# A change to a kernel

A Trainium2 kernel in raw Bass. Each change is traced through the code before it is run; then its result is given, and at the end why.

## The inputs

From the reference program:

~~~python
D_MODEL = 1024
BATCH = 1
SEQ = 512
DEPTH = 1
DEC_BATCH = 1
DEC_SEQ = 512
PAST_LEN = 128
GRID_W = 64
POOL_WINDOWS = (2, 4, 8, 16)
POOL_GROUP = 128
POOL_WIDTH = POOL_GROUP * len(POOL_WINDOWS)
N_HEADS = 8
N_KV_HEADS = 2
HEAD_DIM = 64
Q_WIDTH = N_HEADS * HEAD_DIM
KV_WIDTH = N_KV_HEADS * HEAD_DIM
ROPE_THETA = 10000.0
Q_BLOCK = 128
IN_WIDTH = POOL_WIDTH + Q_WIDTH + 2 * KV_WIDTH + 2 * D_MODEL
N_KEYS = 128
N_EXPERTS = N_KEYS * N_KEYS
PEER_HEADS = 8
PEER_QDIM = 256
PEER_HALF = PEER_QDIM // 2
PEER_TOPK = 16
TOKEN_CHUNK = 128
EPS = 1e-6
kernel_name = "hybrid_pool_gqa_peer_encoder"
_drawn_inputs = setup_inputs
def setup_inputs(seed: int = 0) -> dict:
    key = jax.random.key(seed)
    ks = jax.random.split(key, 17)
    f32 = jnp.float32
    nrm = lambda k, shape: jax.random.normal(k, shape, f32)
    return {
        "x_prompt": nrm(ks[0], (BATCH, SEQ, D_MODEL)),
        "x_sample": nrm(ks[1], (DEC_BATCH, DEC_SEQ, D_MODEL)),
        "g_mix": 1.0 + 0.05 * nrm(ks[2], (DEPTH, D_MODEL)),
        "w_in": nrm(ks[3], (DEPTH, D_MODEL, IN_WIDTH)) * D_MODEL ** -0.5,
        "pool_w": nrm(ks[4], (DEPTH, len(POOL_WINDOWS), POOL_GROUP, POOL_GROUP)) * POOL_GROUP ** -0.5,
        "pool_scale": 1.0 + 0.1 * nrm(ks[5], (DEPTH, POOL_WIDTH)),
        "q_norm": 1.0 + 0.05 * nrm(ks[6], (DEPTH, HEAD_DIM)),
        "k_norm": 1.0 + 0.05 * nrm(ks[7], (DEPTH, HEAD_DIM)),
        "w_pool_out": nrm(ks[8], (DEPTH, POOL_WIDTH, D_MODEL)) * POOL_WIDTH ** -0.5,
        "w_attn_out": nrm(ks[9], (DEPTH, Q_WIDTH, D_MODEL)) * Q_WIDTH ** -0.5,
        "w_out": nrm(ks[10], (DEPTH, D_MODEL, D_MODEL)) * D_MODEL ** -0.5,
        "g_ffn": 1.0 + 0.05 * nrm(ks[11], (DEPTH, D_MODEL)),
        "w_query": nrm(ks[12], (DEPTH, D_MODEL, PEER_HEADS * PEER_QDIM)) * D_MODEL ** -0.5,
        "sub_keys": nrm(ks[13], (DEPTH, PEER_HEADS, 2, N_KEYS, PEER_HALF)) * PEER_HALF ** -0.5,
        "expert_u": nrm(ks[14], (DEPTH, N_EXPERTS, D_MODEL)) * D_MODEL ** -0.5,
        "expert_v": nrm(ks[15], (DEPTH, N_EXPERTS, D_MODEL)) * 0.25,
        "g_final": 1.0 + 0.05 * nrm(ks[16], (D_MODEL,)),
    }
def setup_inputs(seed=0):
    import zlib
    import numpy as np
    out = dict(_drawn_inputs(seed))
    spreads = {}
    factors = {'q_norm': 8.0, 'k_norm': 8.0}
    for name, (base, spread) in spreads.items():
        noise = np.random.default_rng([zlib.crc32(name.encode()), seed]).standard_normal(out[name].shape)
        drawn = base * np.exp(spread * noise) if base else spread * noise
        out[name] = __import__('jax').numpy.asarray(drawn.astype(out[name].dtype))
    for name, factor in factors.items():
        out[name] = (out[name] * factor).astype(out[name].dtype)
    return out
~~~

## The kernel

This version passes the check below. Parts that the changes do not touch are left out, as marked.

~~~python
from contextlib import ExitStack
import concourse.bass as bass
from concourse import mybir
ALU = mybir.AluOpType
ACT = mybir.ActivationFunctionType
AX = mybir.AxisListType
F32 = mybir.dt.float32
U32 = mybir.dt.uint32
P = 128
BATCHES = 2
T = 512
D = 1024
TT = T // P
KD = D // P
WINDOWS = (2, 4, 8, 16)
GROUPS = len(WINDOWS)
HEADS, KV_HEADS, HD = 8, 2, 64
# ... lines 18 to 23 left out
PEER_HEADS, N_KEYS, TOPK = 8, 128, 16
# ... lines 25 to 42 left out
FIRST_RING = 8
SLOTS = PEER_HEADS * TOPK
# ... lines 45 to 50 left out
EARLY = 2
MERGED = ((0, 0), (0, 1), (0, 2), (0, 3), (1, 3), (1, 0), (1, 1), (1, 2))
FINISHED = ((0, 0), (0, 1), (1, 0), (1, 1), (1, 2), (0, 2), (0, 3), (1, 3))
ORDER = [(what, k, s) for what, k in (("u", 0), ("v", 0), ("u", 1), ("v", 1)) for s in range(SLOTS)]
ORDER += [(what, k, s) for what in "uv" for k in range(EARLY, len(GATHERED)) for s in range(SLOTS)]
ROW = {key: n for n, key in enumerate(ORDER)}
LATER_SLOTS = (8, 9, 10, 11, 0, 1, 2, 3, 4, 5, 6, 7)
SLOT_OF = [n % FIRST_RING if n < SLOTS else LATER_SLOTS[(n - SLOTS) % RING] for n in range(len(ORDER))]
TURN_OF = [SLOT_OF[:n].count(SLOT_OF[n]) for n in range(len(ORDER))]
DOTS_AT = (0, SLOTS, 2 * SLOTS, 3 * SLOTS, 0)
# ... lines 61 to 71 left out
QUARTERS = 4
QUAD_ROWS = P // QUARTERS
QUADS = SLOTS // QUARTERS
SUM_BUFS = 4
SUM_W = 2 * QUAD_ROWS - 1
SEGMENTS = (
    (0, {**{("p", c, tp): 1 for c in range(2) for tp in range(2)}, ("pooled",): 2, ("mixed",): 2,
         **{("gate_pool", d): 2 for d in range(KD)}, **{("pool_out", d): 1 for d in range(KD)}}),
# ... lines 80 to 82 left out
_done, _all = [0] * EARLY, 0
# ... lines 84 to 91 left out
assert _done == [QUADS] * EARLY
ROWS_FIRST = 10
LATE_ROWS = (len(GATHERED) - EARLY) * 2 * SLOTS
# ... lines 95 to 98 left out
PARTS_SENT = {0: PEER_HEADS // PIECE - 1, EARLY: 2}
MERGE_AT = {1: (2, PARTS_SENT[EARLY] * PIECE), 9: (3, 0), 26: (4, 0)}
# ... lines 101 to 115 left out
def jobs_of(g):
# ... lines 117 to 133 left out
    for d in range(KD):
        yield (g, "pool_out", d), (g, "pool_out", d // 4)
# ... lines 136 to 152 left out
    for c in range(KD // 2):
        for d in (2 * c, 2 * c + 1):
            yield (g, "gate_attn", d), (g, "gate_attn", c)
        for d in (2 * c, 2 * c + 1):
            yield (g, "attn_out", d), (g, "attn_out", d // 4)
# ... lines 158 to 197 left out
def encoder_kernel(nc, x_prompt, x_sample, w_in, pool_w, w_pool_out, w_attn_out, w_out, w_query,
# ... lines 199 to 202 left out
    with ctx:
# ... lines 204 to 217 left out
        ring = sb("ring", [P, FIRST_RING, D])
# ... lines 219 to 228 left out
        idx = sb("idx", [P, BATCHES, TT * SLOTS], U32)
        gate = sb("gate", [P, BATCHES, TT, SLOTS])
        dots = sb("dots", [P, TT * SLOTS])
# ... lines 232 to 295 left out
        parts = consts[:, 4 * TOKENS_EACH * P:4 * TOKENS_EACH * P + 2 * SLOTS].rearrange("p (a n) -> p a n", a=2)
        chosen_j = consts[:, 4 * TOKENS_EACH * P + 2 * SLOTS:4 * TOKENS_EACH * P + (2 + len(DENSE)) * SLOTS].rearrange(
# ... lines 298 to 300 left out
        def ring_row(n):
            slot = SLOT_OF[n]
            return ring[:, slot, :] if slot < FIRST_RING else spare[slot - FIRST_RING]
        h2_late = (h2[:, 0, :], h2[:, 1, :], h2[:, 0, :], h2[:, 1, :], consts[:, 0:D])
        def x1_last(b, t):
            return h2[:, t - EARLY, :] if b == 0 and t >= EARLY else x1s[b][:, t, :]
        x1_dram = nc.dram_tensor("x1_late", (P, EARLY * D), F32, kind="Internal").ap()
        h2t_dram = nc.dram_tensor("h2_late", (P, KD, EARLY * P), F32, kind="Internal").ap()
        def negated(d):
            at0 = (2 * SLOTS, 3 * SLOTS, 0)[d]
            return dots[:, at0:at0 + SLOTS]
# ... lines 312 to 314 left out
        ids_f = idx_f[:, 1, EARLY, :]
        def turned_ids(k):
            return idx[:, 1, k * SLOTS:(k + 1) * SLOTS]
# ... lines 318 to 380 left out
        def all_used(eng, key):
            last = {}
            for s in range(SLOTS):
# ... lines 384 to 388 left out
        def _(sp):
# ... lines 390 to 406 left out
            for g in range(len(GROUP_OF)):
                for n, chunk in enumerate(chunk_order(g)):
# ... lines 409 to 417 left out
                    elif name == "pool_out":
                        src = w_pool_out[:, c * 512:(c + 1) * 512].rearrange("(g p) n -> p g n", p=P)
                        dst = dst.rearrange("p (g n) -> p g n", g=GROUPS)
                    elif name == "attn_out":
# ... lines 422 to 478 left out
            for j in range(COL_SLOTS, N_KEYS):
# ... lines 480 to 484 left out
                if j == X1_BACK_AT:
                    sp.wait_ge(x1_spilled, 16)
                    all_used(sp, ("u", len(GATHERED) - 1))
                    sp.dma_start(h2[:, 0:EARLY, :].rearrange("p a d -> p (a d)"), x1_dram).then_inc(x1_back, 16)
                load_column(j)
        FIRST_ALL, CONSTS_ALL = 2 * 16, 7 * 16
        def chunk_landed(eng, chunk):
            m = CHUNKS.index(chunk)
            count = 0
            for n in range(m % WSLOTS, m + 1, WSLOTS):
                count += 2 if CHUNKS[n][1] == "attn_out" else 1
# ... lines 496 to 498 left out
        def _(pe):
# ... lines 500 to 530 left out
            def sum_rows(*key):
# ... lines 532 to 537 left out
                for r in quads:
                    rows = [ROW["v", k, QUARTERS * r + q] for q in range(QUARTERS)]
                    for n in rows:
                        landed(pe, n)
                    pe.wait_ge(sum_w_ready, SUM_BASE[part] + r - SUM_FIRST[part] + 1)
                    for half in range(2):
                        for q, n in enumerate(rows):
# ... lines 545 to 556 left out
            def turn_weights(g, k):
                pe.wait_ge(weighed, k + 1)
                bank = fill(g, "wT", k)
                done(nc.tensor.transpose(bank[:, 0:P], dots[:, DOTS_AT[k]:DOTS_AT[k] + SLOTS], ident[:]), g, "wT", k)
# ... lines 561 to 632 left out
            def attention(g):
# ... lines 634 to 636 left out
                def scores(m):
# ... lines 638 to 643 left out
                    for half in range(KV_HEADS):
                        rows = slice(half * HD, (half + 1) * HD)
                        ins = nc.tensor.matmul(pair[half][:], qTs[g][rows, j, (t - t0) * P:(t - t0 + 1) * P],
                                               kTs[b][rows, :], start=True, stop=True)
# ... lines 648 to 672 left out
            for g, (b, tiles) in enumerate(GROUP_OF):
# ... lines 674 to 685 left out
                for d in range(KD):
                    feature_major((g, "pool_out", d), (g, "pool_out", d // 4), mixedTs[b], d % 4 * P, GROUPS)
                    if g == FIRST_GROUP[1]:
                        sum_rows("pool_out", d)
# ... lines 690 to 700 left out
                for c in range(KD // 2):
# ... lines 702 to 706 left out
                    for d in (2 * c, 2 * c + 1):
                        feature_major((g, "attn_out", d), (g, "attn_out", d // 4), attnT, d % 4 * P, PAIRS)
# ... lines 709 to 791 left out
        def _(act):
# ... lines 793 to 822 left out
            def weigh_until(part, last):
                k = SEGMENTS[part][0]
                last = min(last, SUM_LAST[part] + 1)
                for r in range(prepared[part], last):
# ... lines 827 to 832 left out
                    w = dots[:, DOTS_AT[k]:DOTS_AT[k] + SLOTS].rearrange("p (q r) -> p q r", q=QUARTERS)
# ... lines 834 to 881 left out
            def pool_gates(g):
# ... lines 883 to 886 left out
                if g == FIRST_GROUP[1]:
                    for d in range(KD):
                        filled(act, g, "pool_out", d)
                        weigh_sums("pool_out", d)
# ... lines 891 to 978 left out
            def take_weights(k):
                move(dots[:, DOTS_AT[k]:DOTS_AT[k] + SLOTS], (LAST_GROUP[1], "wT", k), view=lambda bank: bank[:, 0:SLOTS])
# ... lines 981 to 985 left out
            def gelu(k):
                all_used(act, ("u", k))
                d = dots[:, DOTS_AT[k]:DOTS_AT[k] + SLOTS]
# ... lines 989 to 1035 left out
            def finish(n):
# ... lines 1037 to 1039 left out
                else:
                    k = GATHERED.index((b, t))
                    if k < EARLY:
# ... lines 1043 to 1101 left out
        def _(pool):
            for n, (what, k, s) in enumerate(ORDER):
                b, t = GATHERED[k]
                turned = what == "v" and k < EARLY
# ... lines 1106 to 1114 left out
                ids = turned_ids(k)[:, token:token + 1] if turned else idx[:, b, t * SLOTS + s:t * SLOTS + s + 1]
                if n == SLOTS:
# ... lines 1117 to 1125 left out
        def _(dve):
# ... lines 1127 to 1138 left out
            dotted = [0]
            def dot(count):
                for d in range(dotted[0], dotted[0] + count):
                    k, s = divmod(d, SLOTS)
                    n = ROW["u", k, s]
                    landed(dve, n)
                    row = ring_row(n)
                    nc.vector.tensor_tensor_reduce(row, row, h2_late[k], 1.0, 0.0, ALU.mult, ALU.add,
                                                   dots[:, DOTS_AT[k] + s:DOTS_AT[k] + s + 1]).then_inc(
                                                       slot_used[SLOT_OF[n]], 1)
                dotted[0] += count
            added = [EARLY * SLOTS]
            def add(count):
                for d in range(added[0], added[0] + count):
                    k, s = divmod(d, SLOTS)
# ... lines 1154 to 1163 left out
            def rows(count):
                dots_left = min(count, len(GATHERED) * SLOTS - dotted[0])
                dot(dots_left)
# ... lines 1167 to 1173 left out
            def square_heads(b, rows=0):
                if b == 0:
                    dve.wait_ge(consts_loaded, CONSTS_ALL)
                for t in range(TT):
# ... lines 1178 to 1181 left out
                    dot(rows)
                    qk = qkv[b][:, t, 0:Q_W + KV_W]
                    link(nc.vector.tensor_tensor(rope1, qk, qk, ALU.mult))
                    link(nc.vector.tensor_reduce(head_stat[:, t, :], rope1.rearrange("p (h d) -> p h d", d=HD),
                                                 AX.X, ALU.add))
                dve.sem_inc(head_sq_ready, 1)
            def rotate(b, rows=0):
                dve.wait_ge(head_std_ready, b + 1)
                link(nc.vector.reciprocal(head_stat[:], head_stat[:]))
                for t in range(TT):
                    dot(rows)
                    heads = qkv[b][:, t, 0:Q_W + KV_W].rearrange("p (h d) -> p h d", d=HD)
                    r1, r2 = (r.rearrange("p (h d) -> p h d", d=HD) for r in (rope1, rope2))
                    link(nc.vector.tensor_tensor(r1, heads, head_stat[:, t, :].unsqueeze(2).to_broadcast(
                        [P, QK_HEADS, HD]), ALU.mult))
                    step(nc.vector.tensor_tensor(heads[:, 0:HEADS, :], r1[:, 0:HEADS, :],
                                                 qk_norm_sb[:, 0:1, :].to_broadcast([P, HEADS, HD]), ALU.mult))
                    link(nc.vector.tensor_tensor(heads[:, HEADS:, :], r1[:, HEADS:, :],
                                                 qk_norm_sb[:, 1:2, :].to_broadcast([P, KV_HEADS, HD]), ALU.mult))
                    step(nc.vector.tensor_tensor(r1, heads, rope[:, t, 0:1, :].to_broadcast([P, QK_HEADS, HD]),
                                                 ALU.mult))
                    for q in range(2):
                        src = heads.rearrange("p h (a q d) -> p h a q d", a=2, q=2)[:, :, :, 1 - q, :]
                        dst = r2.rearrange("p h (a q d) -> p h a q d", a=2, q=2)[:, :, :, q, :]
                        sin = rope[:, t, 1:2, :].rearrange("p o (a q d) -> p o a q d", a=2, q=2)[:, :, :, q, :]
                        step(nc.vector.tensor_tensor(dst, src, sin.to_broadcast([P, QK_HEADS, 2, HD // 4]), ALU.mult))
                    sync()
                    pairs = qkv[b][:, t, 0:Q_W].rearrange("p (j a d) -> p a j d", j=PAIRS, d=HD)
                    for half in range(KV_HEADS):
                        hs = slice(half * PAIRS, (half + 1) * PAIRS)
                        step(nc.vector.tensor_tensor(pairs[:, half], r1[:, hs, :], r2[:, hs, :], ALU.add))
                    link(nc.vector.tensor_tensor(heads[:, HEADS:, :], r1[:, HEADS:, :], r2[:, HEADS:, :], ALU.add))
                    dve.sem_inc(roped, 1)
            def pool_out(g, rows=0):
                cols = token_cols(g)
                merged = mergeds[GROUP_OF[g][0]]
                for d in range(KD):
                    dot(rows)
                    bank = filled(dve, g, "pool_out", d)
                    nc.vector.tensor_tensor(merged[:, d, cols], merged[:, d, cols],
                                            bank[:, 0:cols.stop - cols.start],
                                            ALU.mult).then_inc(frees(g, "pool_out", d), 1)
            def row_max(g, i):
                bank = filled(dve, g, "s", i)
                if i >= 4:
                    dve.wait_ge(exp_ready, STEPS_BEFORE[g] + i - 3)
                nc.vector.tensor_reduce(neg_max[:, i % 4:i % 4 + 1], bank[:], AX.X, ALU.max,
                                        negate=True).then_inc(max_ready, 1)
            def invert_sum(g, i):
                dve.wait_ge(exp_ready, STEPS_BEFORE[g] + i + 1)
                total = prob_sum[:, i % 4:i % 4 + 1]
                nc.vector.reciprocal(total, total).then_inc(frees(g, "s", i), 1)
                if g == 0:
                    moved(dve, g, "s", i)
                    nc.vector.tensor_scalar(probs[0][:, i % 4, :], probs[0][:, i % 4, :], total,
                                            None, ALU.mult).then_inc(probs_ready, 1)
            def attention(g, rows=0):
                n = len(attention_steps(g))
                row_max(g, 0)
                row_max(g, 1)
                for i in range(0, n, 2):
                    invert_sum(g, i)
                    invert_sum(g, i + 1)
                    if i == 0 and g:
                        softmax(g - 1)
                    dot(rows)
                    if i + 2 < n:
                        row_max(g, i + 2)
                        row_max(g, i + 3)
                    dot(rows)
            def attn_out_step(g, d):
                cols = token_cols(g)
                merged = mergeds[GROUP_OF[g][0]]
                moved(dve, g, "gate_attn", d)
                bank = filled(dve, g, "attn_out", d)
                a = gate_attn[:, d % 2, cols]
                nc.vector.tensor_tensor(a, a, bank[:, 0:cols.stop - cols.start],
                                        ALU.mult).then_inc(frees(g, "attn_out", d), 1)
                moved(dve, g, "attn_out", d)
                nc.vector.tensor_tensor(merged[:, d, cols], merged[:, d, cols], a, ALU.add).then_inc(merged_ready, 1)
            def attn_out(g, rows=0):
# ... lines 1263 to 1270 stand in the diff
            def turn_ids(g, k):
                bank = filled(dve, g, "ids", k)
                nc.vector.tensor_copy(turned_ids(k), bank[:, 0:SLOTS]).then_inc(frees(g, "ids", k), 1)
                moved(dve, g, "ids", k)
                dve.sem_inc(ids_turned, 1)
            def out_steps(g):
                b = GROUP_OF[g][0]
                dve.wait_ge(res_loaded, 16 * (g + 1))
                for c in range(D // CHUNK):
                    for tp in tile_pairs(g):
                        bank = filled(dve, g, "out", c, tp)
                        x = x1s[b][:, tp[0]:tp[-1] + 1, c * CHUNK:(c + 1) * CHUNK]
                        nc.vector.tensor_tensor(x, x, bank[:, 0:len(tp) * CHUNK].rearrange("p (t n) -> p t n", n=CHUNK),
                                                ALU.add).then_inc(frees(g, "out", c, tp), 1)
                        if (c, tp) != (D // CHUNK - 1, tile_pairs(g)[-1]):
                            yield
            def out(g, rows=0):
                for _ in out_steps(g):
                    dot(rows)
            def norm2(g):
                b, tiles = GROUP_OF[g]
                if g == 0:
                    dve.wait_ge(g_loaded, 16)
                st = stat[:, 1, tiles[0]:tiles[-1] + 1]
                dve.wait_ge(squared, D // CHUNK * TILES_BEFORE[g + 1])
                nc.vector.tensor_reduce(st, square_sum[:, tiles[0]:tiles[-1] + 1, :], AX.X,
                                        ALU.add).then_inc(squares_added, 1)
                dve.wait_ge(std2_ready, g + 1)
                link(nc.vector.reciprocal(st, st))
                for half, ready in enumerate((h2_half, h2_ready)):
                    cols = slice(half * D // 2, (half + 1) * D // 2)
                    for t in tiles:
                        nc.vector.scalar_tensor_tensor(out=h2_to_turn(b, t)[:, cols], in0=x1s[b][:, t, cols],
                                                       scalar=stat[:, 1, t:t + 1], in1=g_row[:, cols], op0=ALU.mult,
                                                       op1=ALU.mult).then_inc(ready, 1)
            def norm2_again(k):
                b, t = GATHERED[k]
                if k == len(GATHERED) - 1:
                    filled(dve, LAST_GROUP[1], "w", W_JOBS - 2)
                    filled(dve, LAST_GROUP[1], "w", W_JOBS - 1)
                nc.vector.scalar_tensor_tensor(out=h2_late[k], in0=x1s[b][:, t, :], scalar=stat[:, 1, t:t + 1],
                                               in1=g_row[:], op0=ALU.mult, op1=ALU.mult).then_inc(h2_ready, 1)
                dve.wait_ge(h2_ready, TILES_BEFORE[-1] + AGAIN.index(k) + 1)
            def top_halves(g, hp, only=None):
                moved(dve, g, "keys", hp)
                s = score[:, hp % 4]
                of_group = GROUP_OF[g][1]
                tiles = [(of_group.index(t), t) for t in only or of_group]
                ns = {n: step(nc.vector.max(best[:, t, hp, 0:8], s[:, n, :])) for n, t in tiles}
                for n, t in tiles:
                    after(ns[n])
                    ns[n] = step(nc.vector.max_index(best_at[:, t, hp, 0:8], best[:, t, hp, 0:8], s[:, n, :]))
                for n, t in tiles:
                    after(ns[n])
                    ns[n] = step(nc.vector.match_replace(s[:, n, :], best[:, t, hp, 0:8], s[:, n, :], LOWEST))
                for n, t in tiles:
                    after(ns[n])
                    ns[n] = step(nc.vector.max(best[:, t, hp, 8:16], s[:, n, :]))
                for n, t in tiles:
                    after(ns[n])
                    ins = nc.vector.max_index(best_at[:, t, hp, 8:16], best[:, t, hp, 8:16], s[:, n, :])
                if only == (TT - 1,):
                    step(ins)
                else:
                    ins.then_inc(halves_done, 1)
            def candidates(out, first, second, count):
                for a, rows, cols, off in CAND_RUNS:
                    dst = out[:, :, off:off + rows * cols]
                    left, right = first[:, :, a:a + rows], second[:, :, 0:cols]
                    if cols == 1:
                        right = right.to_broadcast([P, count, rows])
                    elif rows == 1:
                        left = left.to_broadcast([P, count, cols])
                    else:
                        dst = dst.rearrange("p h (a b) -> p h a b", b=cols)
                        left = left.unsqueeze(3).to_broadcast([P, count, rows, cols])
                        right = right.unsqueeze(2).to_broadcast([P, count, rows, cols])
                    step(nc.vector.tensor_tensor(dst, left, right, ALU.add))
            def merge_steps(b, t, first=0, last=PEER_HEADS, fine=False):
                g = next(n for n, (bb, tiles) in enumerate(GROUP_OF) if bb == b and t in tiles)
# ... lines 1351 to 1411 left out
                ins = nc.vector.tensor_copy(
                    idx[:, b, t * SLOTS:(t + 1) * SLOTS].rearrange("p (h k) -> p h k", k=TOPK)[:, heads], found[:, heads])
                if whole:
                    ins.then_inc(idx_ready, 1)
                elif (b, t) in (GATHERED[0], GATHERED[EARLY]):
# ... lines 1417 to 1419 left out
                if whole and (b, t) in GATHERED[:EARLY]:
                    dve.wait_ge(idx_ready, MERGED.index((b, t)) + 1)
                    nc.vector.tensor_copy(ids_f, idx[:, b, t * SLOTS:(t + 1) * SLOTS]).then_inc(ids_copied, 1)
# ... lines 1423 to 1454 left out
            def column():
                j = columns[0]
                weigh_column()
                rows(ROWS_BY[j] - (ROWS_BY[j - 1] if j else ROWS_FIRST))
                if j in AGAIN_AT:
                    norm2_again(AGAIN_AT[j])
                if j in SOFTMAX_AT:
                    softmax(MERGED.index(GATHERED[SOFTMAX_AT[j]]))
                if j in WEIGH_AT:
                    weigh(WEIGH_AT[j])
                if j - 1 in FINISH_AT:
                    finish(FINISH_AT[j - 1])
            def weigh(k):
                b, t = GATHERED[k]
                dve.wait_ge(gelu_ready, k + 1)
                d = dots[:, DOTS_AT[k]:DOTS_AT[k] + SLOTS]
                nc.vector.tensor_tensor(d, d, gate[:, b, t, :], ALU.mult).then_inc(weighed, 1)
                dve.wait_ge(weighed, k + 1)
            def add_sums(part):
                k = SEGMENTS[part][0]
                b, t = GATHERED[k]
                for q in range(QUARTERS):
                    used(dve, ROW["v", k, QUARTERS * SUM_LAST[part] + q])
                for half in range(2):
                    x = x1s[b][:, t, half * 512:(half + 1) * 512]
                    n = step(nc.vector.tensor_tensor(x, x, sums[half], ALU.add))
                after(n)
                dve.sem_inc(sums_added, 1)
            def split_ids(d):
                b, t = DENSE[d]
                if d:
                    filled(dve, LAST_GROUP[1], "chosen", d - 1)
                ids = idx[:, b, t * SLOTS:(t + 1) * SLOTS]
                part_u = chosen_j[:, d, :].bitcast(U32)
                for a, (op, imm) in enumerate(((ALU.logical_shift_right, 7), (ALU.bitwise_and, N_KEYS - 1))):
                    link(nc.vector.tensor_scalar(part_u, ids, imm, None, op))
                    link(nc.vector.tensor_copy(parts[:, a, :], part_u))
                dve.sem_inc(parts_ready, 1)
            def one_hots(n):
                d, first = n // JOBS_PER_TILE, n % JOBS_PER_TILE * TOKENS_EACH
                if first == 0:
                    moved(dve, LAST_GROUP[1], "chosen", d)
                if n >= 2:
                    filled(dve, LAST_GROUP[1], "w", n - 2)
                i, j, w = chosen(d)
                at1 = n % 2 * TOKENS_EACH
                step(nc.vector.tensor_tensor(one_hot_i[:, at1:at1 + TOKENS_EACH, :],
                                             iota[:].unsqueeze(1).to_broadcast([P, TOKENS_EACH, N_KEYS]),
                                             i[:, first:first + TOKENS_EACH].unsqueeze(2).to_broadcast(
                                                 [P, TOKENS_EACH, N_KEYS]), ALU.is_equal))
                for r in range(by_vector(n)):
                    col = slice(first + r, first + r + 1)
                    last = step(nc.vector.tensor_scalar(one_hot_j[:, at1 + r, :], iota[:], j[:, col], w[:, col],
                                                        ALU.is_equal, ALU.mult))
                after(last)
                dve.sem_inc(one_hot_ready, 1)
            def add_dense():
                dve.wait_ge(x1_back, 16)
                for d, (b, t) in enumerate(DENSE):
                    if d < len(DENSE) - 1:
                        dve.wait_ge(tile_done, d + 1)
                    else:
                        dve.wait_ge(col_added, N_KEYS)
                    for n in range(2):
                        x = x1_last(b, t)[:, n * 512:(n + 1) * 512]
                        last = step(nc.vector.tensor_tensor(x, x, dense_out[2 * d + n][:], ALU.add))
                    after(last)
                    dve.sem_inc(dense_added, 1)
            def finish(n):
                b, t = FINISHED[n]
                dve.wait_ge(g_loaded, 32)
                dve.wait_ge(std3_ready, n + 1)
                st = last_stat[:, n:n + 1]
                link(nc.vector.reciprocal(st, st))
                nc.vector.scalar_tensor_tensor(out=x1_last(b, t), in0=x1_last(b, t), scalar=st,
                                               in1=g_row[:], op0=ALU.mult, op1=ALU.mult).then_inc(y_ready, 1)
            step(nc.vector.memset(eps[:], EPS))
            norm1(0)
            square_heads(0)
            rotate(0)
            pool_out(0)
            attention(0)
            attn_out(0)
            out(0)
            norm2(0)
            for hp in range(HALVES):
# ... lines 1541 to 1547 stand in the diff
            dot(4)
            out(1, 3)
            norm2(1)
            dot(4)
            for hp in range(HALVES):
                top_halves(1, hp)
                dot(2)
                if hp == HALVES - 6:
                    norm1(1)
            dot(SLOTS - dotted[0])
            weigh(0)
            square_heads(1)
            merge(0, 1)
            rotate(1)
            merge(0, 2)
            merge(0, 3)
            pool_out(2)
            add_sums(0)
            attention(2, 1)
# ... lines 1567 to 1576 stand in the diff
            for c in range(HALVES // 2):
                for step_ in range(4):
                    if c == 0:
                        dot(min(4, EARLY * SLOTS - dotted[0]))
                    for n in early_weights(c, step_):
                        one_hots(n)
                    if c and step_ < 2:
                        top_halves(2, 2 * c - 2 + step_)
                    if step_ == 2 and c in PIECES:
                        t, first = PIECES[c]
                        piece = merge_steps(1, t, first, first + PIECE, fine=True)
                    for _ in zip(range(PARTS_AT[step_]), piece):
                        pass
                if c == 0:
                    weigh(1)
                if c == CHOSEN_AFTER - 1:
                    split_ids(1)
            for hp in (HALVES - 2, HALVES - 1):
                top_halves(2, hp, (TT - 1,))
            merge(1, TT - 1, first=PEER_HEADS - PIECE)
            split_ids(2)
            softmax(4)
            rest = tuple(range(TT - 1))
            top_halves(2, HALVES - 2, rest)
            for n in range(2 * JOBS_PER_TILE, W_JOBS):
                one_hots(n)
                if n == 2 * JOBS_PER_TILE + 3:
                    top_halves(2, HALVES - 1, rest)
                if n == W_JOBS - 2:
                    add_sums(1)
            rows(ROWS_FIRST)
            while columns[0] < N_KEYS:
                if columns[0] in MERGE_AT:
                    k, first = MERGE_AT[columns[0]]
                    merge(*GATHERED[k], column, first)
                else:
                    column()
            finish(len(FINISH_AT))
            add_dense()
            for n in range(len(FINISH_AT) + 1, len(FINISHED)):
                finish(n)
def shape_constants(np):
    band = np.zeros((P, GROUPS, BAND_W), np.float32)
    s, t = np.arange(T)[:, None], np.arange(T)[None, :]
    for g, w in enumerate(WINDOWS):
        lo, hi = np.clip(t - w // 2, 0, T), np.clip(t + w - w // 2, 0, T)
        m = ((s >= lo) & (s < hi)) / (hi - lo).astype(np.float32) - (s == t)
        for kind, tile in enumerate((0, 1, TT - 1)):
            band[:, g, kind * P:(kind + 1) * P] = m[tile * P:(tile + 1) * P, tile * P:(tile + 1) * P]
        band[:, g, 3 * P:3 * P + EDGE] = m[0:P, P:P + EDGE]
        band[:, g, 3 * P + EDGE:] = m[P:2 * P, P - EDGE:P]
    quarter = HD // 4
    inv = np.float32(ROPE_THETA) ** (-np.arange(quarter, dtype=np.float32) / np.float32(quarter))
    rope = np.zeros((P, TT, 2, 2, 2, quarter), np.float32)
    tok = np.arange(T).reshape(TT, P).T
    for axis, pos in enumerate((tok // GRID_W, tok % GRID_W)):
        ang = pos.astype(np.float32)[:, :, None] * inv.astype(np.float32)
        rope[:, :, 0, axis] = np.cos(ang)[:, :, None]
        rope[:, :, 1, axis, 0] = -np.sin(ang)
        rope[:, :, 1, axis, 1] = np.sin(ang)
    iota = np.broadcast_to(np.arange(P, dtype=np.float32), (P, P))
    return {"ident_c": np.eye(P, dtype=np.float32), "band_c": band,
            "rope_c": rope.reshape(P, TT, 2, HD), "iota_c": np.ascontiguousarray(iota)}
def kernel(**inputs):
    import numpy as np
    import concourse.bacc as bacc
    from concourse.bass_utils import run_bass_kernel_spmd
    a = {k: np.asarray(v) for k, v in inputs.items()}
    columns = lambda v, n: np.ascontiguousarray(v.reshape(n, P).T)
    arrays = {
        "x_prompt": a["x_prompt"], "x_sample": a["x_sample"], "w_in": a["w_in"][0], "pool_w": a["pool_w"][0],
        "w_pool_out": a["w_pool_out"][0], "w_attn_out": a["w_attn_out"][0], "w_out": a["w_out"][0],
        "w_query": a["w_query"][0],
        "keysT": a["sub_keys"][0].reshape(HALVES * N_KEYS, P).T,
        "expert_u": a["expert_u"][0], "expert_v": a["expert_v"][0],
        "expert_uT": a["expert_u"][0].reshape(N_KEYS, N_KEYS, KD, P).transpose(3, 1, 2, 0).reshape(P, N_KEYS, D),
        "g_mix": columns(a["g_mix"][0], KD), "pool_scale": columns(a["pool_scale"][0], GROUPS),
        "q_norm": a["q_norm"][0], "k_norm": a["k_norm"][0], "g_ffn": a["g_ffn"][0], "g_final": a["g_final"],
        **shape_constants(np),
    }
    nc = bacc.Bacc("TRN2", target_bir_lowering=False, num_devices=1)
    given, args = {}, []
    for name, v in arrays.items():
        v = np.ascontiguousarray(v)
        given[f"in_{name}"] = v
        args.append(nc.dram_tensor(f"in_{name}", v.shape, mybir.dt.from_np(v.dtype), kind="ExternalInput").ap())
    for n in range(BATCHES):
# ... lines 1664 to 1667 left out
~~~

## The check

Each version is built for the chip and then run in the instruction-level simulator with its race detector on. The run must end, and the outputs must be finite and agree with the reference within bounds. A version can fail by a data race, a semaphore race, a deadlock, NaN or inf, wrong values, a read of memory that it has not written, or a refusal by the build. The simulator fills memory that was never written with NaN and refuses most reads of bytes that still belong to an earlier tile. The race detector takes semaphore waits and drains, with what follows from them, as order. Queue order serves between TensorE's matmuls and transposes, except in the row-tile case below; on another engine it does not order a compute instruction's write after an earlier compute instruction's read, whatever the distance. It also counts as data races, when nothing orders them, two engines on one PSUM bank and 32-partition quadrant, reads included; two matmuls from different row tiles of one tiling mode into one bank and quadrant; and two Pool instructions in which different Q7 cores both read or both write the same 16 partitions, the cores being counted from each operand's start partition. A wait on an engine's compute instruction covers its earlier compute instructions. Most reads of SBUF or PSUM bytes last written under another tensor's name are refused, padding included.

## Change 1, to the kernel above

~~~diff
--- before.py
+++ after.py
@@ -1263,8 +1263,9 @@
                 if g == LAST_GROUP[0]:
                     turn_ids(g, 0)
                 for d in range(KD):
-                    dot(rows)
                     attn_out_step(g, d)
+                    if d < KD - 1:
+                        dot(rows)
             def zero_sums(part):
                 dve.wait_ge(merged_ready, KD * (part + 2))
                 nc.vector.memset(sum_places[part], 0.0).then_inc(sum_w_zeroed, 1)
@@ -1541,7 +1542,8 @@
                 top_halves(0, hp)
                 if hp % (2 * PIECE) == 2 * PIECE - 1:
                     merge(0, 0, first=hp // 2 + 1 - PIECE, last=hp // 2 + 1)
-            pool_out(1, 4)
+            dot(FIRST_RING)
+            pool_out(1)
             attention(1, 1)
             attn_out(1, 3)
             zero_sums(0)
@@ -1567,10 +1569,10 @@
             softmax(2)
             softmax(3)
             split_ids(0)
-            attn_out(2, 7)
+            attn_out(2, 6)
             zero_sums(1)
             turn_ids(2, 1)
-            out(2, 3)
+            out(2, 4)
             norm2(2)
             dot(6)
             piece = iter(())
~~~

### Trace

1. The diff, hunk by hunk.
 - `attn_out`: `dot(rows)` moves behind `attn_out_step(g, d)` and is skipped at d = KD-1. It touches the ring slots, `dots`, `slot_used`, and the "attn_out" banks.
 - `pool_out(1, 4)` becomes `dot(FIRST_RING)` plus `pool_out(1)`: ring slots 0..7 and the "pool_out" banks.
 - `attn_out(2, 7)` becomes `attn_out(2, 6)`, and `out(2, 3)` becomes `out(2, 4)`: the number of dots issued before `weigh(1)`.

2. Sizes needed. KD = 8, so the new `attn_out` issues 7·rows dots where the old one issued 8·rows. `top_halves(2, hp, (TT - 1,))` and `rest = range(TT - 1)` both index `of_group`, so group 2 holds all four tiles of batch 1. `row_max` reduces one bank of 128 queries to one column, so a step is one head of one tile: group 2 has 8·4 = 32 steps. GROUP_OF itself is left out. If group 1 held three tiles, the old code would reach 32+24+24+4+21+4+32 = 141 dots before `dot(SLOTS - dotted[0])`, past the 128 rows of u0. With two tiles it reaches 32+16+24+4+9+4+32 = 121, which fits.

3. CHUNK is left out too. `bank[:, 0:len(tp) * CHUNK]` fills at most one 512-column fp32 bank, as the Trainium skill's PSUM page gives it. With pairs of tiles CHUNK is at most 256. CHUNK 128 would give 15 yields and 128+32+56+45+6 = 267 dots in the old code, above 256, so it is excluded. Thus `out_steps(2)` has 4·2 = 8 steps and 7 yields.

4. `attn_out` at group 1. Can the move expose `a` or `merged` to a race? `dot` writes only its ring row and a `dots` column; `attn_out_step` uses `gate_attn`, `merged` and the bank. The waits `moved` and `filled` stay inside the step. `zero_sums(0)` still waits on `merged_ready`, whose increments are unchanged in number. No conflict.

5. `dot(FIRST_RING)`. Does it ask for a row that needs a later DVE action? It takes n = 0..7, slots 0..7, turn 0 each. The old code took rows 0..3 ahead of the first pool_out step and 4..7 ahead of the second. Their ids come from head 0 (s < TOPK = 16), merged in the first piece of `merge(0, 0, ...)`, before this line. The Pool waits of lines 1106 to 1114 are left out, but eight rows fit eight slots without reuse. No printed dependency holds them back.

6. First segment total, new: 8 + 16 + 21 + 4 + 9 + 4 + 32 = 94. `dot(SLOTS - dotted[0])` then issues 34, and dotted[0] = 128 before `weigh(0)`. `gelu(0)` receives all its dots. This closes at that line.

7. Second segment, old. `attention(2, 1)` has 16 trips with two `dot(1)` each: 32, so 160. `attn_out(2, 7)`: 56, so 216. `out(2, 3)`: 21, so 237. `dot(6)`: 243. At c = 0, `dot(min(4, EARLY * SLOTS - dotted[0]))` runs for four values of step_: 4, 4, 4, 1. Total 256.

8. Second segment, new. 128 + 32 = 160; `attn_out(2, 6)` gives 7·6 = 42, so 202; `out(2, 4)` gives 7·4 = 28, so 230; `dot(6)` gives 236. At c = 0 the remaining need is 20, but min(4, ...) allows 4 per step: 240, 244, 248, 252. For c > 0 no dot is issued. Does anything else make up four? The printed norm2, zero_sums, turn_ids, split_ids and top_halves call no `dot`. No dot argument is passed to softmax, merge or `pool_out(2)` here, and the old total fits exactly under the clip without one.

9. Consequence. After c = 0 the DVE executes `weigh(1)`: `dve.wait_ge(gelu_ready, k + 1)`, that is 2. ACT's `gelu(1)` begins with `all_used(act, ("u", k))`, which concerns every s of u1. Missing are s = 124..127, rows n = 380..383. (380-128) % 12 = 0, so their slots are 8, 9, 10, 11. Can other increments of `slot_used` for these slots stand in? The next users are n = 392..395, v1 rows, whose gathers must wait for the slot to be freed by the missing dots. The missing dots come only from `rows(ROWS_FIRST)`, after `weigh(1)` on the same DVE queue. The Trainium skill calls VectorE's queue strict FIFO, so the DVE cannot pass its wait.

10. `out(2, 4)`: the extra dots sit between steps and each waits with `landed`. At most 230 are done there, and u1 rows up to s = 101 need v0 summed, which the PE does during group 2; the old code reached 237 at the same place. No earlier block appears.

11. Weighing. Bodies of `all_used` and `gelu` are partly left out, but the call shown covers ("u", 1). The shortage of four dots is schedule-independent: DVE waits on ACT, ACT waits on `slot_used` increments queued behind DVE's wait. The reordering in `attn_out` and the burst of eight close clean. The forecast is a hang at `weigh(1)`.

Verdict before the run: it deadlocks (chance of passing: 4 in 100).

### Result

The version deadlocked.

~~~text
DeadlockException: Deadlock detected!
simulate(): machine quiescent with 6 timeline(s) still parked — deadlock:
  Core 0: PE waits for DVE, DVE waits for ACT, ACT waits for PE.
  The program has branches, so an instruction said to be still to come may never run.
  Core 0: PE is stuck at I-4494 (EventSemaphore, just before kernel.py:560): weighed (Sem186) is 1 and must be >= 2. DVE I-17769 (TensorTensor, kernel.py:1472) would add 1, but DVE is stuck at it; 3 more instructions would add to it.
  Core 0: DVE is stuck at I-17769 (TensorTensor, kernel.py:1472): gelu_ready (Sem185) is 1 and must be >= 2. ACT I-7267 (Activation, kernel.py:989) would add 1, but comes 5 instructions after I-7263, where ACT is stuck; 3 more instructions would add to it.
  Core 0: ACT is stuck at I-7263 (EventSemaphore, just after kernel.py:1013): slot_used8 (Sem180) is 21 and must be >= 22. PE I-4621 (Matmult, kernel.py:545) would add 1, but comes 97 instructions after I-4494, where PE is stuck; 74 more instructions would add to it.
  Core 0: PL is stuck at I-10671 (EventSemaphore, just before kernel.py:1122): slot_used8 (Sem180) is 21 and must be >= 22. PE I-4621 (Matmult, kernel.py:545) would add 1, but comes 97 instructions after I-4494, where PE is stuck; 74 more instructions would add to it.
  Core 0: SP is stuck at I-257 (DMACopy, kernel.py:433): bank_filled0 (Sem100) is 69 and must be >= 71. PE I-4543 (Matmult, kernel.py:528) would add 1, but comes 40 instructions after I-4494, where PE is stuck; 19 more instructions would add to it.
~~~

## Trying a fix

Steps 8 and 9 found it. DVE sits at `weigh(1)`, with `gelu_ready` at 1 of 2; ACT needs `slot_used8` at 22 and has 21, row n = 380 being slot 8's twenty-second use. The repair must supply the dropped dots before `weigh(1)`; `dot(6)` follows both retuned loops.

~~~diff
--- before.py
+++ after.py
@@ -1575,5 +1575,5 @@
             out(2, 4)
             norm2(2)
-            dot(6)
+            dot(13)
             piece = iter(())
             for c in range(HALVES // 2):
~~~

The count becomes 128 + 32 + 42 + 28 + 13 = 243 before the c = 0 loop, as in the passing kernel; 4, 4, 4 and 1 then reach 256. The thirteen dots follow norm2(2) in one run, longer than the ring of 12, but each waits for its row and frees its slot in queue order, and no count runs ahead of the old one there. What remains is a race hidden behind the deadlock in the reordered `attn_out`, which looks unlikely. Chance of passing: 90 in 100.

The patched version passed the check.

The run confirms that the deadlock is gone and that no race was hidden behind it; the patched version was not run on a chip. The patch cures the fault and keeps all three hunks. It gives up some spreading: thirteen dots run together after `norm2(2)`, where `dot(10)` would have sufficed (240, then four times 4). Restoring `attn_out(2, 7)` would also reach 243, but takes back part of the change.

## Why change 1 failed

A wait on an in-order queue can pass only if everything that it depends on stands ahead of it or on a queue that is free to run. The code, and VectorE's strict FIFO in the Trainium skill, give the rule. Before the change, 243 dots ahead of the c = 0 loop left 13, within its room for 16. A chip would hang too, since its waits are equally unsatisfiable (not run).

The trace in hindsight. The forecast of a hang at `weigh(1)` was right, and steps 8 and 9 decided it. Step 11's cycle of DVE and ACT holds. The message goes through PE because it names a later matmul that adds to `slot_used8`. With the count at 21, slot 8's v0 rows are already released, so that matmul reads a later v row. Pool is itself parked on the twenty-second release, which is the dot of row n = 380, behind DVE's wait. PE, parked on `weighed`, is held up by the cycle and is no part of it. Steps 2 and 3 inferred the group sizes and the 7 yields, since `GROUP_OF` and `CHUNK` are not printed; the turn of slot 8 at which ACT stalled supports the total. Step 10's claim that PE sums v0 during group 2 rested partly on left-out lines; the run got past that place. The burst of eight dots and the reordered `attn_out` drew no report, and the patched version passed with both in place.

To carry over. When dots are redistributed between phases of an in-order queue, recount the total up to the next wait that needs all of them, and check that a `min` cap on the catch-up loop still leaves room for the remainder.
